# A change to a kernel

A Trainium2 kernel in Tile for eight cores. Each change is traced through the code before it is run; then its result is given, and at the end why.

## The inputs

From the reference program:

~~~python
D_MODEL = 1024
BATCH = 1
SEQ = 512
DEPTH = 2
D_BRANCH = 512
D_MIX = 3 * D_BRANCH
A_HEADS = 4
A_QK_DIM = 64
A_V_DIM = 2 * A_QK_DIM
A_QK_COLS = A_HEADS * 2 * A_QK_DIM
A_V_COLS = A_HEADS * A_V_DIM
B_HEADS = 4
B_QK_DIM = 64
B_V_DIM = 128
B_QK_COLS = B_HEADS * B_QK_DIM
B_V_COLS = B_HEADS * B_V_DIM
RET_CHUNK = 128
ROPE_BASE = 10000.0
C_GROUPS = 4
C_GROUP_DIM = D_BRANCH // C_GROUPS
POOL_WINDOWS = (2, 4, 8, 16)
NUM_BUCKETS = 32
MAX_DISTANCE = 128
Q_BLOCK = 128
EPS = 1e-6
COLUMN_SIZES = (A_QK_COLS, A_QK_COLS, A_V_COLS, D_BRANCH,
                B_QK_COLS, B_QK_COLS, B_V_COLS, D_BRANCH,
                D_BRANCH, D_BRANCH)
D_IN = 2 * A_QK_COLS + A_V_COLS + 2 * B_QK_COLS + B_V_COLS + 4 * D_BRANCH
kernel_name = "hybrid_diffattn_retention_pool_encoder"
_drawn_inputs = setup_float32
def setup_float32(seed: int = 0) -> dict:
    key = jax.random.key(0)
    ks = jax.random.split(key, 11)
    x = jax.random.normal(ks[0], (BATCH, SEQ, D_MODEL), jnp.float32)
    norm_w = 1.0 + 0.05 * jax.random.normal(ks[1], (DEPTH, D_MODEL), jnp.float32)
    w_in = jax.random.normal(ks[2], (DEPTH, D_MODEL, D_IN), jnp.float32) * D_MODEL ** -0.5
    diff_lambda = 0.1 * jax.random.normal(ks[3], (DEPTH, 4, A_QK_DIM), jnp.float32)
    diff_subln_w = 1.0 + 0.05 * jax.random.normal(ks[4], (DEPTH, A_V_DIM), jnp.float32)
    e = jnp.stack([5.0 + jnp.arange(B_HEADS, dtype=jnp.float32),
                   5.5 + jnp.arange(B_HEADS, dtype=jnp.float32)])
    ret_decay_logit = (jnp.log(jnp.power(2.0, e) - 1.0)[None]
                       + 0.05 * jax.random.normal(ks[5], (DEPTH, 2, B_HEADS), jnp.float32))
    pool_w = jax.random.normal(ks[6], (DEPTH, C_GROUPS, C_GROUP_DIM, C_GROUP_DIM), jnp.float32) * C_GROUP_DIM ** -0.5
    pool_scale = 0.5 + 0.1 * jax.random.normal(ks[7], (DEPTH, D_BRANCH), jnp.float32)
    w_out = jax.random.normal(ks[8], (DEPTH, D_MIX, D_MODEL), jnp.float32) * D_MIX ** -0.5
    rel_bias = 0.1 * jax.random.normal(ks[9], (NUM_BUCKETS, A_HEADS), jnp.float32)
    final_norm_w = 1.0 + 0.05 * jax.random.normal(ks[10], (D_MODEL,), jnp.float32)
    return {'x': x, 'norm_w': norm_w, 'w_in': w_in, 'diff_lambda': diff_lambda,
            'diff_subln_w': diff_subln_w, 'ret_decay_logit': ret_decay_logit,
            'pool_w': pool_w, 'pool_scale': pool_scale, 'w_out': w_out,
            'rel_bias': rel_bias, 'final_norm_w': final_norm_w}
def setup_float32(seed=0):
    import zlib
    import numpy as np
    out = dict(_drawn_inputs(seed))
    spreads = {}
    factors = {'diff_lambda': 4.214, 'diff_subln_w': 3.336}
    for name, (base, spread) in spreads.items():
        noise = np.random.default_rng([zlib.crc32(name.encode()), seed]).standard_normal(out[name].shape)
        drawn = base * np.exp(spread * noise) if base else spread * noise
        out[name] = __import__('jax').numpy.asarray(drawn.astype(out[name].dtype))
    for name, factor in factors.items():
        out[name] = (out[name] * factor).astype(out[name].dtype)
    return out
def setup_inputs():
    return {k: jnp.asarray(v).astype(jnp.bfloat16) for k, v in setup_float32(0).items()}
~~~

## The kernel

This version passes the check below. Parts that the changes do not touch are left out, as marked.

~~~python
import math
import ml_dtypes
import numpy as np
from concourse import bass, mybir
from concourse.libnrt import (
    PhysicalAddress,
    get_dma_mask_from_physical,
    logical_to_physical_core_id,
)
from concourse.kernels.custom_comms.operand import DstId, remote_transfer
A = mybir.ActivationFunctionType
OP = mybir.AluOpType
AX = mybir.AxisListType
BF = mybir.dt.bfloat16
F32 = mybir.dt.float32
I16 = mybir.dt.int16
EPS = 1e-6
OFF = dict(aq=0, ak=512, av=1024, ag=1536, bq=2048, bk=2304, bv=2560, bg=3072, cu=3584, cg=4096)
def input_shard_spec():
    heads = ("core_b", "hbm")
    return {
        "x": (None, "core_a", None),
        "rel_bias": (None, heads),
        "pool_w": (None, heads, None, None),
        "pool_scale": (None, heads),
        "ret_decay_logit": (None, None, heads),
    }
def _bucket(d):
    half, exact = 16, 8
    n = np.abs(d)
    nf = np.maximum(n, 1).astype(np.float32)
    large = exact + (np.log(nf / np.float32(exact)) / np.float32(math.log(128 / exact))
                     * np.float32(half - exact)).astype(np.int32)
    large = np.minimum(large, half - 1)
    return np.where(d > 0, half, 0) + np.where(n < exact, n, large)
def _constants():
    bf = ml_dtypes.bfloat16
    eye = np.eye(128, dtype=np.float32)
    pair = (np.arange(128)[:, None] % 64 == np.arange(128)[None, :] % 64) * 0.125
    cc = np.concatenate([eye, eye[::-1], pair], 1)
    cb = np.zeros((8, 128, 1024), np.float32)
    for c in range(8):
        j, h = c % 4, c // 4
        w = (2, 4, 8, 16)[j]
        s = np.arange(256) + 256 * h
        lo = np.clip(s - w // 2, 0, 512)
        hi = np.clip(s + (w - w // 2), 0, 512)
        inv = 1.0 / (hi - lo)
        for b in range(4):
            base = 256 * h + 128 * b if b < 2 else 256 * (1 - h) + 128 * (b - 2)
            sp = np.arange(128)[:, None] + base
            cb[c, :, b * 256:(b + 1) * 256] = ((sp >= lo) & (sp < hi)) * inv - (sp == s)
    cf = np.zeros((2, 128, 259), np.float32)
    theta = 1.0 / (10000.0 ** np.linspace(0.0, 1.0, 32))
    for h in range(2):
# ... lines 56 to 65 left out
def _masks(ps, pds):
    n = len(pds)
    per = min(16 // n, 8)
    taken, out = 0, [0] * n
    order = sorted(range(n), key=lambda i: bin(get_dma_mask_from_physical(ps, pds[i])).count("1"))
    for i in order:
        free = get_dma_mask_from_physical(ps, pds[i]) & ~taken
        mine = [e for e in range(16) if free >> e & 1][:per]
        assert len(mine) == per
        out[i] = sum(1 << e for e in mine)
        taken |= out[i]
    return out
def _exchange(tc, cc, sem, sends, done):
    for arm in tc.SwitchCoreId([mybir.EngineType.Pool], n=512):
        r = arm.logical % 8
        todo = sends(r)
        pds = [logical_to_physical_core_id(arm.logical - r + d, arm.node_id_4, trn_type="TRN2") for d, _, _ in todo]
        transfers = []
        for pd, mask, (_, src, dst) in zip(pds, _masks(arm.pa.phys, pds), todo):
            pa = PhysicalAddress.from_phys(pd)
            transfers.append(remote_transfer(dst_ids=[DstId(rid=pa.rid, pnc=pa.pnc)], dma_engine_mask=mask,
                                             remote_sem=sem.sem, src=src, dst=dst))
        cc.remote_dma_fused(transfers, local_sem=done)
def kernel(tc, ins, outs):
    with tc.manual_schedule():
        _kernel(tc, ins, outs)
def _kernel(tc, ins, outs):
# ... lines 93 to 98 left out
    scr = nc.dram_tensor("bias_scr", [1, 1024], BF)
    with (tc.sbuf_pool(name="sbuf", bufs=1) as pool, tc.sbuf_pool(name="work", bufs=2) as work,
          tc.psum_pool(name="ps", bufs=4) as pp, tc.psum_pool(name="ps2", bufs=2) as pp2):
        def T(shape, dt, name):
            return pool.tile(shape, dt, name=name)
        def bank(name, dt=F32):
            n = 512 if dt == F32 else 1024
            return pp.tile([128, n], dt, name=name, tag="bank")
        def pair_bank(name):
            return pp2.tile([128, 2, 512], F32, name=name, tag="pair")
        pid = nc.sync.partition_id()
        j = nc.sync.snap(pid % 4)
        h = nc.sync.snap(pid // 4)
        PK = [T([128, 512], BF, f"pk{l}") for l in range(2)]
        PV = [[T([128, 384], BF, f"pv{l}{b}") for b in range(2)] for l in range(2)]
        MX0 = [T([128, 4, 256], BF, f"mx0{i}") for i in range(3)]
        MX1 = [T([128, 4, 64], BF, f"mx1{i}") for i in range(3)]
        XR1 = T([128, 8, 64], BF, "xr1t")
        XT1 = [T([128, 4, 256], BF, f"xt1{i}") for i in range(2)]
        ST = T([4, 256], F32, "st")
        OB = T([128, 8, 512], BF, "OB")
        shared = [t[:] for t in (*PK, *PV[0], *PV[1], *MX0, *MX1, *XT1, XR1, ST, OB)]
        xr = [T([128, 1024], BF, f"xr{b}") for b in range(2)]
        CC = T([128, 384], BF, "CC")
        PR = T([40, 128], BF, "PR")
# ... lines 124 to 143 left out
        nc.gpsimd.dma_start(out=PR[22:30, 0:64], in_=ins["diff_lambda"].rearrange("l a d -> (l a) d"))
        nc.gpsimd.dma_start(out=PR[32:40], in_=ins["final_norm_w"].rearrange("(k p) -> k p", p=128))
        W = [{n: T([128, 8, w], BF, f"W{n}{l}") for n, w in
              (("ak", 128), ("bk", 128), ("aq", 128), ("bq", 128), ("vu", 384), ("ag", 128), ("bg", 128), ("cg", 128))}
             for l in range(2)]
        def wload(l, name, tile=None, dst=0, width=128, ks=slice(0, 8)):
            src = ins["w_in"][l, :, bass.ds(j * width + OFF[name], width)].rearrange("(k p) f -> p k f", p=128)
            return nc.sync.dma_start(out=W[l][tile or name][:, ks, dst:dst + width], in_=src[:, ks])
        nc.sync.dma_start(out=oh_s[:], in_=oh_d[bass.ds(h, 1)].rearrange("o p f -> p (o f)"))
        wload(0, "ak")
        wload(0, "bk", width=64)
        CF = T([128, 259], F32, "CF")
        nc.sync.dma_start(out=CF[:], in_=cf_d[bass.ds(h, 1)].rearrange("o p f -> p (o f)"))
        wload(0, "aq")
        wload(0, "bq", width=64)
        ident = CC[:, 0:128]
        flip = CC[:, 128:256]
        dup = CC[:, 256:384]
        tab = CF[:, 0:256]
# ... lines 163 to 168 left out
        nc.vector.memset(OB[0:64], 0.0)
        def keep_warm(n, dst=None):
            dst = bank("wps")[:] if dst is None else dst
            for _ in range(n):
                nc.tensor.matmul(dst, warm[:, 0:128], warm[:, 0:dst.shape[1]], start=True, stop=True)
        keep_warm(7)
        gs = T([1, 1024], BF, "gs")
        gp = pair_bank("gp")
        for i in range(2):
            nc.tensor.matmul(gp[0:1, i], rb[:], oh_s[:, 512 * i:512 * i + 512], start=True, stop=True)
        da, db = T([128, 384], F32, "da"), T([128, 384], F32, "db")
# ... lines 180 to 198 left out
        TB = T([128, 2, 384], BF, "TB")
# ... lines 200 to 202 left out
        XT0 = T([128, 8, 256], BF, "xt0")
        tps = [bank("tp", BF), bank("tp", BF)]
        def transpose_x(b):
            for k in range(8):
                nc.tensor.transpose(tps[k // 4][:, 256 * (k % 4) + 128 * b:256 * (k % 4) + 128 * b + 128],
                                    xr[b][:, 128 * k:128 * k + 128], ident)
# ... lines 209 to 214 left out
                nc.vector.tensor_scalar(XT0[:, k], src, nwf[:, k:k + 1], 0.0, op0=OP.mult, op1=OP.add)
            else:
                nc.scalar.activation(XT0[:, k], src, A.Copy, scale=nwf[:, k:k + 1])
        def dupcols(l, n, eng):
            eng.tensor_copy(W[l][n][:, :, 64:96], W[l][n][:, :, 32:64])
            eng.tensor_copy(W[l][n][:, :, 96:128], W[l][n][:, :, 0:32])
        dupcols(0, "bk", nc.vector)
        nc.vector.tensor_scalar(da[:], dd[:], 0.0, 0.0, op0=OP.max, op1=OP.add)
        nc.vector.tensor_scalar(db[:], dd[:], -1.0, 0.0, op0=OP.mult, op1=OP.max)
        bulk = []
        def in_turn(dma, after=None):
            if len(bulk) >= 4:
                after = bulk[-4]
            if after is not None:
                tc.add_manual_dep(dma.ins, after.ins.name,
                                  mybir.DependencyInfo(mybir.DependencyClass.Sync, mybir.DependencyReason.DATA), reason="load order")
            bulk.append(dma)
        def gate_loads(l, after=None):
            for name in (("cu",) if l else ()) + ("bg", "cg", "ag"):
                to = W[l]["vu"][:, :, 256:384] if name == "cu" else W[l][name][:]
                src = ins["w_in"][l, :, bass.ds(j * 128 + OFF[name], 128)].rearrange("(k p) f -> p k f", p=128)
                for k in (0, 4):
                    in_turn(nc.sync.dma_start(out=to[:, k:k + 4], in_=src[:, k:k + 4]), after)
                    after = None
        gate_loads(0)
        CB = T([128, 1024], BF, "CB")
        in_turn(nc.sync.dma_start(out=CB[:], in_=cb_d[bass.ds(pid, 1)].rearrange("o p f -> p (o f)")))
        pw = T([128, 2, 128], BF, "pw")
        in_turn(nc.sync.dma_start(out=pw[:], in_=ins["pool_w"].rearrange("l o c d -> c (l o) d")))
        xc = T([128, 2, 256], BF, "xc")
        in_turn(nc.sync.dma_start(out=xc[:], in_=ins["x"][0, :, bass.ds(j * 256, 256)].rearrange("(b p) d -> p b d", p=128)))
        WO0 = T([128, 12, 256], BF, "WO0")
        for i in (2, 0, 1):
            in_turn(nc.sync.dma_start(out=WO0[:, 4 * i:4 * i + 4],
                                      in_=ins["w_out"][0, 512 * i:512 * i + 512, bass.ds(j * 256, 256)].rearrange("(k p) f -> p k f", p=128)))
        for name, tile, dst, width in (("ak", "ak", 0, 128), ("bk", "bk", 0, 64), ("aq", "aq", 0, 128), ("bq", "bq", 0, 64),
                                       ("av", "vu", 0, 128), ("bv", "vu", 128, 128)):
            src = ins["w_in"][1, :, bass.ds(j * width + OFF[name], width)].rearrange("(k p) f -> p k f", p=128)
            for k in range(0, 8, 4 if width == 128 else 8):
                e = k + (4 if width == 128 else 8)
                in_turn(nc.sync.dma_start(out=W[1][tile][:, k:e, dst:dst + width], in_=src[:, k:e]))
        DT = [T([128, 2, 384], F32, f"DT{l}") for l in range(2)]
        PT = T([128, 40], F32, "PT")
        nlam = T([128, 2], F32, "nlam")
        swl = T([128, 2], F32, "swl")
        lg = T([128, 2, 2], F32, "lg")
        lamp = T([64, 2, 2], F32, "lamp")
        lgo = T([128, 2, 2], F32, "lgo")
        def small_parameters():
            pr = bank("pr", BF)
            nc.tensor.transpose(pr[:, 0:40], PR[:, :], ident[0:40, 0:40])
            nc.vector.tensor_copy(PT[:], pr[:, 0:40])
            lv = PT[0:64, 22:30].rearrange("p (l a) -> p l a", l=2)
            nc.vector.tensor_mul(lamp[:], lv[:, :, 0::2], lv[:, :, 1::2])
        def lambdas():
            lps = bank("lps")
            nc.tensor.matmul(lps[:, 0:4], onesf[0:64, :], lamp[:].rearrange("p l a -> p (l a)"), start=True, stop=True)
            lame = T([128, 2, 2], F32, "lame")
            nc.scalar.activation(lame[:].rearrange("p l a -> p (l a)"), lps[:, 0:4], A.Exp)
            nc.gpsimd.tensor_sub(nlam[:], lame[:, :, 1], lame[:, :, 0])
            for l in range(2):
                li = 0.8 - 0.6 * math.exp(-0.3 * l)
                nc.gpsimd.tensor_scalar(nlam[:, l:l + 1], nlam[:, l:l + 1], -li, 0.0, op0=OP.add, op1=OP.add)
                nc.gpsimd.tensor_scalar(swl[:, l:l + 1], PT[:, 16 + l:17 + l], 1.0 - li, 0.0, op0=OP.mult, op1=OP.add)
        def decay_start(l):
            nc.gpsimd.tensor_scalar(DT[l][:, 0], db[:], lg[:, l, 1:2], 0.0, op0=OP.mult, op1=OP.add)
        def decay_tables(l):
            nc.vector.scalar_tensor_tensor(DT[l][:, 0], da[:], lg[:, l, 0:1], DT[l][:, 0], op0=OP.mult, op1=OP.add)
            nc.scalar.activation(DT[l][:, 0], DT[l][:, 0], A.Exp)
            nc.scalar.activation(DT[l][:, 1], dd[:], A.Exp, scale=lgo[:, l, 0:1], bias=lgo[:, l, 1:2])
# ... lines 285 to 288 left out
        def decay_parameters():
            nc.gpsimd.tensor_scalar(lg[:], dl[:], 0.0, 0.0, op0=OP.min, op1=OP.add)
            nc.gpsimd.tensor_sub(lg[:], lg[:], lgn[:])
            lsel = T([128, 2, 2], F32, "lsel")
            nc.gpsimd.tensor_mul(lsel[:], lg[:], CF[:, 257:259].unsqueeze(1).broadcast_to([128, 2, 2]))
            lown = T([128, 2], F32, "lown")
            nc.gpsimd.tensor_add(lown[:], lsel[:, :, 0], lsel[:, :, 1])
            nc.gpsimd.tensor_scalar(lgo[:, :, 0], lown[:], CF[:, 256:257], 0.0, op0=OP.mult, op1=OP.add)
            nc.gpsimd.tensor_scalar(lgo[:, :, 1], lown[:], 256.0, 0.0, op0=OP.mult, op1=OP.add)
        with tc.collective(replica_groups=[list(range(8))], shared_outs=shared, sems=20) as cc:
            S = list(cc.sems)
            def layer(l, xt, order, stats, send_mixed, hooks, also_send):
                Wl = W[l]
                EK = T([128, 512], BF, f"ek{l}")
                EV = [T([128, 384], BF, f"ev{l}{b}") for b in range(2)]
                def projT(dst, w, between=None):
                    for n, k in enumerate(order):
                        if n == 4 and between is not None:
                            between()
                        nc.tensor.matmul(dst, Wl[w][:, k], xt(k), start=n == 0, stop=n == 7)
                ka, kb = bank("ka"), bank("kb")
                scales = []
                projT(ka[:, 0:256], "ak", lambda: scales.extend(stats()))
                rb_, rc_, tabr = scales
                projT(kb[:, 0:256], "bk")
                def scaled(dst, src, c=1.0):
                    if rb_ is None:
                        nc.vector.tensor_scalar(dst, src, c, 0.0, op0=OP.mult, op1=OP.add)
                    else:
                        nc.vector.scalar_tensor_tensor(dst, src, c, rb_[:], op0=OP.mult, op1=OP.mult)
                scaled(EK[:, 0:256], ka[:, 0:256])
                hooks[3]()
                nc.vector.tensor_mul(EK[:, 256:512], kb[:, 0:256], tabr)
                _exchange(tc, cc, S[2 * l], lambda r: [(r ^ 4, EK[:], PK[l][:])], S[14])
                cc.wait_inc(S[2 * l], 8, acquire=[PK[l][:]])
                qp, qbp = bank("qp"), bank("qbp")
                projT(qp[:, 0:256], "aq")
                projT(qbp[:, 0:256], "bq")
                qa = T([128, 256], BF, "qa")
                scaled(qa[:], qp[:, 0:256], 0.125)
                qb0 = T([128, 256], BF, "qb0")
                nc.vector.tensor_mul(qb0[:], qbp[:, 0:256], tabr)
                hooks[0]()
                def vu_half(b):
                    pv = bank("pvp")
                    for n, k in enumerate(order):
                        nc.tensor.matmul(pv[:, 0:384], xt(k)[:, 128 * b:128 * b + 128], Wl["vu"][:, k], start=n == 0, stop=n == 7)
                    if rc_ is None:
                        nc.scalar.copy(EV[b][:], pv[:, 0:384])
                    else:
                        nc.scalar.activation(EV[b][:], pv[:, 0:384], A.Copy, scale=rc_[:, b:b + 1])
                def send_values(b):
                    sem = S[2 * l + 1] if b else S[17 + l]
                    _exchange(tc, cc, sem, lambda r: [(r ^ 4, EV[b][:], PV[l][b][:])], S[14])
                    cc.wait_inc(sem, 8, acquire=[PV[l][b][:]])
                KX, VX = (EK, PK[l]), (EV, PV[l])
                sds = [T([128, 2, 256], BF, f"sd{a}") for a in range(2)]
                sps = []
                def retention_scores(a):
                    sps.append(bank("sp"))
                    for s, b in enumerate((1, 0)):
                        nc.tensor.matmul(sps[a][:, 256 * s:256 * s + 256], KX[a][:, 256 + 128 * b:384 + 128 * b], qb[:], start=True, stop=True)
                def retention_decay(a):
                    d0 = DT[l][:, a, 0:256]
                    decay = bass.AP(tensor=d0.tensor, offset=d0.offset, ap=[list(d0.ap[0]), [128, 2], [1, 256]])
                    nc.vector.tensor_mul(sds[a][:], sps[a][:].rearrange("p (s q) -> p s q", s=2), decay)
                mx = T([128, 2, 2, 2], F32, "mx")
                l1 = [pair_bank("l1"), pair_bank("l1")]
                def logits(a):
                    for u in range(2):
                        for m in range(2):
                            nc.tensor.matmul(l1[u][:, m, 256 * a:256 * a + 256], flip, TB[:, a, 128 - 128 * u:384 - 128 * u],
                                             start=True, stop=False)
                        for m in range(2):
                            nc.tensor.matmul(l1[u][:, m, 256 * a:256 * a + 256], qa[64 * m:64 * m + 64, 128 * u:128 * u + 128],
                                             KX[a][64 * m:64 * m + 64, 0:256], start=False, stop=True)
                        nc.vector.reduce_max(mx[:, u, :, a], l1[u][:, :, 256 * a:256 * a + 256], axis=AX.X)
                        if a == 1:
                            nc.vector.tensor_reduce(nmx[:, u], mx[:, u], axis=AX.X, op=OP.max, negate=True)
                nmx = T([128, 2, 2], F32, "nmx")
                P = [T([128, 2, 512], BF, f"P{u}") for u in range(2)]
                sm = T([128, 2, 2], F32, "sm")
                D = [T([128, 2, 128], BF, f"D{u}") for u in range(2)]
                def softmax_exp(u):
                    for m in range(2):
                        nc.scalar.activation(P[u][:, m], l1[u][:, m], A.Exp, bias=nmx[:, u, m:m + 1], accum_out=sm[:, u, m:m + 1])
                aT = pair_bank("aT")
                aT4 = aT[:].rearrange("p a (b q) -> p (a b) q", b=2)
                aTs = T([128, 4, 256], BF, "aTs")
                def diagonals(u):
                    nc.vector.reciprocal(sm[:, u], sm[:, u])
                    nc.vector.tensor_mul(sm[:, u, 1:2], sm[:, u, 1:2], nlam[:, l:l + 1])
                    for m in range(2):
                        nc.vector.tensor_scalar(D[u][:, m], ident, sm[:, u, m:m + 1], 0.0, op0=OP.mult, op1=OP.add)
                def combine(u):
                    for kb_ in range(4):
                        for m in range(2):
                            nc.tensor.matmul(aT4[:, kb_, 128 * u:128 * u + 128], P[u][:, m, 128 * kb_:128 * kb_ + 128], D[u][:, m],
                                             start=m == 0, stop=m == 1)
                    nc.vector.tensor_copy(aTs[:, :, 128 * u:128 * u + 128], aT4[:, :, 128 * u:128 * u + 128])
                logits(0)
                qdp = bank("qdp")
                nc.tensor.matmul(qdp[:, 0:256], dup, qb0[:], start=True, stop=True)
                qb = T([128, 256], BF, "qb")
# ... lines 393 to 398 left out
                def gate(i, w):
                    gps[i] = bank(f"g{w}")
                    projT(gps[i][:, 0:256], w)
                def gate_act(i):
                    nc.scalar.activation(gn[:, i], gn[:, i], A.Exp, scale=-1.0)
                    nc.scalar.activation(gn[:, i], gn[:, i], A.Ln, bias=1.0)
                    nc.scalar.activation(gn[:, i], gn[:, i], A.Exp, scale=-1.0)
                def gate_evac(i):
                    scaled(g[:, i], gps[i][:, 0:256])
                    nc.vector.tensor_scalar(gn[:, i], g[:, i], -44.0, 0.0, op0=OP.max, op1=OP.add)
                    gate_act(i)
                vu_half(0)
                send_values(0)
# ... lines 412 to 424 left out
                gate_evac(2)
                combine(1)
                pc = bank("pc")
                for b in range(4):
                    nc.tensor.matmul(pc[:, 0:256], VX[b // 2][b % 2][:, 256:384], CB[:, 256 * b:256 * b + 256], start=b == 0, stop=b == 3)
                pcs = T([128, 256], BF, "pcs")
                nc.vector.tensor_copy(pcs[:], pc[:, 0:256])
                gate(0, "ag")
# ... lines 433 to 472 left out
            def quad(r):
                return [r - r % 4 + i for i in range(4)]
            def sender(first, dst):
                def send(br, mix):
                    _exchange(tc, cc, S[first + br], lambda r: [(d, mix[:], dst[br][:, r % 4]) for d in quad(r)], S[14])
                    cc.wait_inc(S[first + br], 16, acquire=[dst[br][:]])
                return send
            def nothing():
                pass
            layer(0, lambda k: XT0[:, k], range(8), lambda: (None, None, tab), sender(4, MX0),
                  (lambda: (decay_parameters(), decay_start(0), small_parameters()), lambda: (lambdas(), decay_tables(0)), nothing, lambda: dupcols(0, "bq", nc.vector)), nothing)
            for n in ("bk", "bq"):
                dupcols(1, n, nc.gpsimd)
            decay_start(1)
            decay_tables(1)
            xo = [bank("xo0"), bank("xo1")]
            for d in range(2):
# ... lines 490 to 504 left out
            def send_input(d):
                _exchange(tc, cc, S[7 + d], lambda r: [(q, xb[d][:], XT1[d][:, r % 4]) for q in quad(r)], S[14])
                cc.wait_inc(S[7 + d], 16, acquire=[XT1[d][:]])
# ... lines 508 to 515 left out
            _exchange(tc, cc, S[9], lambda r: [(d, sts[:], ST[r % 4:r % 4 + 1]) for d in quad(r)], S[14])
            cc.wait_inc(S[9], 16, acquire=[ST[:]])
            send_input(1)
            for d in range(2):
                moved = nc.vector.tensor_copy(xw[:, :, d], xo[d][:, 0:256].rearrange("p (i s) -> p i s", i=4))
            del bulk[:]
            gate_loads(1, moved)
            keep_warm(5)
            def stats1():
                rbp = bank("rbp")
                nc.tensor.matmul(rbp[:, 0:256], onesf[0:4, :], ST[:], start=True, stop=True)
                rb1 = T([128, 256], F32, "rb1")
                nc.scalar.activation(rb1[:], rbp[:, 0:256], A.Ln, bias=eps[:], scale=1.0 / 1024)
                nc.scalar.activation(rb1[:], rb1[:], A.Exp, scale=-0.5)
                rcp = bank("rcp")
                for b in range(2):
                    nc.tensor.matmul(rcp[:, b:b + 1], ST[:, 128 * b:128 * b + 128], onesf[0:4, 0:1], start=True, stop=True)
                rc1 = T([128, 2], F32, "rc1")
                nc.scalar.activation(rc1[:], rcp[:, 0:2], A.Ln, bias=eps[:], scale=1.0 / 1024)
                nc.scalar.activation(rc1[:], rc1[:], A.Exp, scale=-0.5)
                tabr = T([128, 256], F32, "tabr")
                nc.vector.tensor_mul(tabr[:], tab, rb1[:])
                return rb1, rc1, tabr[:]
            def send1(br, mix):
                _exchange(tc, cc, S[10 + br], lambda r: [(d, mix[:, 64 * i:64 * i + 64], MX1[br][:, r % 4]) for i, d in enumerate(quad(r))], S[14])
                cc.wait_inc(S[10 + br], 16, acquire=[MX1[br][:]])
            def send_residual():
                _exchange(tc, cc, S[15], lambda r: [(d, xw[:, i], XR1[:, 2 * (r % 4):2 * (r % 4) + 2]) for i, d in enumerate(quad(r))], S[14])
                cc.wait_inc(S[15], 16, acquire=[XR1[:]])
            WO1 = T([128, 12, 1024], BF, "WO1")
            def last_weights():
                for i in range(8, 20):
                    k = i % 12
                    in_turn(nc.sync.dma_start(out=WO1[:, k], in_=ins["w_out"][1, 128 * k:128 * k + 128]))
            layer(1, lambda k: XT1[k % 2][:, k // 2], (0, 2, 4, 6, 1, 3, 5, 7), stats1, send1,
                  (last_weights, nothing, nothing, nothing), send_residual)
            fo = [bank("fo0"), bank("fo1")]
            for k in range(8):
                nc.tensor.matmul(fo[k // 4][:, 64 * (k % 4):64 * (k % 4) + 64], ident, XR1[:, k],
# ... lines 555 to 562 left out
            fsq = T([128, 8, 64], BF, "fsq")
            fow = T([128, 8, 64], BF, "fow")
            part = [fo[d][:, 0:256].rearrange("p (k r) -> p k r", k=4) for d in range(2)]
            for e in range(2):
                nc.scalar.activation(fsq[:, 4 * e:4 * e + 4], part[e], A.Square)
                d = 1 - e
                nc.vector.tensor_mul(fow[:, 4 * d:4 * d + 4], part[d], PT[:, 32 + 4 * d:36 + 4 * d].unsqueeze(2).broadcast_to([128, 4, 64]))
            fps = bank("fps")
            ftp = [bank(f"ftp{c}", BF) for c in range(2)]
# ... lines 572 to 584 left out
            for arm in tc.SwitchCoreId([mybir.EngineType.Pool], n=512):
                r = arm.logical % 8
                pa = PhysicalAddress.from_phys(logical_to_physical_core_id(arm.logical - r, arm.node_id_4, trn_type="TRN2"))
                eng = [e for e in range(16) if get_dma_mask_from_physical(arm.pa.phys, pa.phys) >> e & 1][-8:]
                for p, sem in ((0, 13), (32, 19)):
                    cc.remote_dma_fused([remote_transfer(dst_ids=[DstId(rid=pa.rid, pnc=pa.pnc)], dma_engine_mask=sum(1 << e for e in eng),
                                                         remote_sem=S[sem].sem, src=fin[p:p + 32], dst=OB[p:p + 32, r])], local_sem=S[14])
                if r == 0:
                    cc.wait_inc(S[13], 64, acquire=[OB[0:32]])
                    cc.wait_inc(S[19], 64, acquire=[OB[32:64]])
            cc.remote_dma_broadcast_einops(OB[64:128], fin[64:128], remote_sem=S[16], repeat="R p f -> S p R f")
            cc.wait_inc(S[16], 16, acquire=[OB[64:128]])
            cc.wait_inc(S[14], 10 * 16 + 8 * 8, acquire_for_writing=[fin[:]], block_collective=True)
        ov = outs[0][0].rearrange("(h j p) (c f) -> c h p j f", h=2, j=4, c=2)
        for c, p, n in ((0, 0, 32), (0, 32, 32), (1, 0, 64)):
            for hh in range(2):
                eng = nc.sync if hh == 0 else nc.scalar
                eng.dma_start(out=ov[c, hh, p:p + n], in_=OB[64 * c + p:64 * c + p + n, 4 * hh:4 * hh + 4])
~~~

## The check

Each version is built for the chip and then run in the instruction-level simulator with its race detector on. The run must end, and the outputs must be finite and agree with the reference within bounds. A version can fail by a data race, a semaphore race, a deadlock, NaN or inf, wrong values, a read of memory that it has not written, or a refusal by the build. The simulator fills memory that was never written with NaN and refuses most reads of bytes that still belong to an earlier tile. Tile gives a tile its slot at its first write; tiles of one tag take their slots in the order in which the code first writes them, while other ready work may be reordered; a deadlock over slots is found when the kernel is built.

## Change 1, to the kernel above

~~~diff
--- before.py
+++ after.py
@@ -38,7 +38,7 @@
     eye = np.eye(128, dtype=np.float32)
     pair = (np.arange(128)[:, None] % 64 == np.arange(128)[None, :] % 64) * 0.125
     cc = np.concatenate([eye, eye[::-1], pair], 1)
-    cb = np.zeros((8, 128, 1024), np.float32)
+    cb = np.zeros((8, 128, 320), np.float32)
     for c in range(8):
         j, h = c % 4, c // 4
         w = (2, 4, 8, 16)[j]
@@ -46,10 +46,12 @@
         lo = np.clip(s - w // 2, 0, 512)
         hi = np.clip(s + (w - w // 2), 0, 512)
         inv = 1.0 / (hi - lo)
-        for b in range(4):
+        at = 0
+        for b, first, n in ((0, 0, 144), (1, 112, 144), (2, 240, 16), (3, 0, 16)):
             base = 256 * h + 128 * b if b < 2 else 256 * (1 - h) + 128 * (b - 2)
             sp = np.arange(128)[:, None] + base
-            cb[c, :, b * 256:(b + 1) * 256] = ((sp >= lo) & (sp < hi)) * inv - (sp == s)
+            cb[c, :, at:at + n] = (((sp >= lo) & (sp < hi)) * inv - (sp == s))[:, first:first + n]
+            at += n
     cf = np.zeros((2, 128, 259), np.float32)
     theta = 1.0 / (10000.0 ** np.linspace(0.0, 1.0, 32))
     for h in range(2):
@@ -109,7 +111,7 @@
         pid = nc.sync.partition_id()
         j = nc.sync.snap(pid % 4)
         h = nc.sync.snap(pid // 4)
-        PK = [T([128, 512], BF, f"pk{l}") for l in range(2)]
+        PK = [[T([128, 256], BF, f"pk{l}{i}") for i in range(2)] for l in range(2)]
         PV = [[T([128, 384], BF, f"pv{l}{b}") for b in range(2)] for l in range(2)]
         MX0 = [T([128, 4, 256], BF, f"mx0{i}") for i in range(3)]
         MX1 = [T([128, 4, 64], BF, f"mx1{i}") for i in range(3)]
@@ -117,7 +119,7 @@
         XT1 = [T([128, 4, 256], BF, f"xt1{i}") for i in range(2)]
         ST = T([4, 256], F32, "st")
         OB = T([128, 8, 512], BF, "OB")
-        shared = [t[:] for t in (*PK, *PV[0], *PV[1], *MX0, *MX1, *XT1, XR1, ST, OB)]
+        shared = [t[:] for t in (*PK[0], *PK[1], *PV[0], *PV[1], *MX0, *MX1, *XT1, XR1, ST, OB)]
         xr = [T([128, 1024], BF, f"xr{b}") for b in range(2)]
         CC = T([128, 384], BF, "CC")
         PR = T([40, 128], BF, "PR")
@@ -144,18 +146,18 @@
         nc.gpsimd.dma_start(out=PR[22:30, 0:64], in_=ins["diff_lambda"].rearrange("l a d -> (l a) d"))
         nc.gpsimd.dma_start(out=PR[32:40], in_=ins["final_norm_w"].rearrange("(k p) -> k p", p=128))
         W = [{n: T([128, 8, w], BF, f"W{n}{l}") for n, w in
-              (("ak", 128), ("bk", 128), ("aq", 128), ("bq", 128), ("vu", 384), ("ag", 128), ("bg", 128), ("cg", 128))}
+              (("ak", 128), ("bkq", 128), ("aq", 128), ("vu", 384), ("ag", 128), ("bg", 128), ("cg", 128))}
              for l in range(2)]
         def wload(l, name, tile=None, dst=0, width=128, ks=slice(0, 8)):
             src = ins["w_in"][l, :, bass.ds(j * width + OFF[name], width)].rearrange("(k p) f -> p k f", p=128)
             return nc.sync.dma_start(out=W[l][tile or name][:, ks, dst:dst + width], in_=src[:, ks])
         nc.sync.dma_start(out=oh_s[:], in_=oh_d[bass.ds(h, 1)].rearrange("o p f -> p (o f)"))
         wload(0, "ak")
-        wload(0, "bk", width=64)
+        wload(0, "bk", "bkq", 0, 64)
+        wload(0, "bq", "bkq", 64, 64)
         CF = T([128, 259], F32, "CF")
         nc.sync.dma_start(out=CF[:], in_=cf_d[bass.ds(h, 1)].rearrange("o p f -> p (o f)"))
         wload(0, "aq")
-        wload(0, "bq", width=64)
         ident = CC[:, 0:128]
         flip = CC[:, 128:256]
         dup = CC[:, 256:384]
@@ -171,6 +173,11 @@
             dst = bank("wps")[:] if dst is None else dst
             for _ in range(n):
                 nc.tensor.matmul(dst, warm[:, 0:128], warm[:, 0:dst.shape[1]], start=True, stop=True)
+        DKQ = T([128, 2, 128], BF, "DKQ")
+        pick = ident.rearrange("p (a d) -> p a d", a=2)
+        nc.gpsimd.tensor_copy(DKQ[:, :, 0:64], pick)
+        nc.gpsimd.tensor_copy(DKQ[:, :, 64:96], pick[:, :, 32:64])
+        nc.gpsimd.tensor_copy(DKQ[:, :, 96:128], pick[:, :, 0:32])
         keep_warm(7)
         gs = T([1, 1024], BF, "gs")
         gp = pair_bank("gp")
@@ -215,12 +222,9 @@
                 nc.vector.tensor_scalar(XT0[:, k], src, nwf[:, k:k + 1], 0.0, op0=OP.mult, op1=OP.add)
             else:
                 nc.scalar.activation(XT0[:, k], src, A.Copy, scale=nwf[:, k:k + 1])
-        def dupcols(l, n, eng):
-            eng.tensor_copy(W[l][n][:, :, 64:96], W[l][n][:, :, 32:64])
-            eng.tensor_copy(W[l][n][:, :, 96:128], W[l][n][:, :, 0:32])
-        dupcols(0, "bk", nc.vector)
         nc.vector.tensor_scalar(da[:], dd[:], 0.0, 0.0, op0=OP.max, op1=OP.add)
         nc.vector.tensor_scalar(db[:], dd[:], -1.0, 0.0, op0=OP.mult, op1=OP.max)
+        BANDS = ((0, 0, 0, 144, 0), (0, 1, 112, 144, 144), (1, 0, 240, 16, 288), (1, 1, 0, 16, 304))
         bulk = []
         def in_turn(dma, after=None):
             if len(bulk) >= 4:
@@ -237,7 +241,7 @@
                     in_turn(nc.sync.dma_start(out=to[:, k:k + 4], in_=src[:, k:k + 4]), after)
                     after = None
         gate_loads(0)
-        CB = T([128, 1024], BF, "CB")
+        CB = T([128, 320], BF, "CB")
         in_turn(nc.sync.dma_start(out=CB[:], in_=cb_d[bass.ds(pid, 1)].rearrange("o p f -> p (o f)")))
         pw = T([128, 2, 128], BF, "pw")
         in_turn(nc.sync.dma_start(out=pw[:], in_=ins["pool_w"].rearrange("l o c d -> c (l o) d")))
@@ -247,12 +251,14 @@
         for i in (2, 0, 1):
             in_turn(nc.sync.dma_start(out=WO0[:, 4 * i:4 * i + 4],
                                       in_=ins["w_out"][0, 512 * i:512 * i + 512, bass.ds(j * 256, 256)].rearrange("(k p) f -> p k f", p=128)))
-        for name, tile, dst, width in (("ak", "ak", 0, 128), ("bk", "bk", 0, 64), ("aq", "aq", 0, 128), ("bq", "bq", 0, 64),
-                                       ("av", "vu", 0, 128), ("bv", "vu", 128, 128)):
-            src = ins["w_in"][1, :, bass.ds(j * width + OFF[name], width)].rearrange("(k p) f -> p k f", p=128)
-            for k in range(0, 8, 4 if width == 128 else 8):
-                e = k + (4 if width == 128 else 8)
-                in_turn(nc.sync.dma_start(out=W[1][tile][:, k:e, dst:dst + width], in_=src[:, k:e]))
+        def second_loads(names, after=None):
+            for name, tile, dst, width in names:
+                src = ins["w_in"][1, :, bass.ds(j * width + OFF[name], width)].rearrange("(k p) f -> p k f", p=128)
+                for k in range(0, 8, 4 if width == 128 else 8):
+                    e = k + (4 if width == 128 else 8)
+                    in_turn(nc.sync.dma_start(out=W[1][tile][:, k:e, dst:dst + width], in_=src[:, k:e]), after)
+                    after = None
+        second_loads((("ak", "ak", 0, 128), ("bk", "bkq", 0, 64), ("bq", "bkq", 64, 64), ("aq", "aq", 0, 128)))
         DT = [T([128, 2, 384], F32, f"DT{l}") for l in range(2)]
         PT = T([128, 40], F32, "PT")
         nlam = T([128, 2], F32, "nlam")
@@ -277,7 +283,7 @@
                 nc.gpsimd.tensor_scalar(nlam[:, l:l + 1], nlam[:, l:l + 1], -li, 0.0, op0=OP.add, op1=OP.add)
                 nc.gpsimd.tensor_scalar(swl[:, l:l + 1], PT[:, 16 + l:17 + l], 1.0 - li, 0.0, op0=OP.mult, op1=OP.add)
         def decay_start(l):
-            nc.gpsimd.tensor_scalar(DT[l][:, 0], db[:], lg[:, l, 1:2], 0.0, op0=OP.mult, op1=OP.add)
+            return nc.gpsimd.tensor_scalar(DT[l][:, 0], db[:], lg[:, l, 1:2], 0.0, op0=OP.mult, op1=OP.add)
         def decay_tables(l):
             nc.vector.scalar_tensor_tensor(DT[l][:, 0], da[:], lg[:, l, 0:1], DT[l][:, 0], op0=OP.mult, op1=OP.add)
             nc.scalar.activation(DT[l][:, 0], DT[l][:, 0], A.Exp)
@@ -295,39 +301,58 @@
             nc.gpsimd.tensor_add(lown[:], lsel[:, :, 0], lsel[:, :, 1])
             nc.gpsimd.tensor_scalar(lgo[:, :, 0], lown[:], CF[:, 256:257], 0.0, op0=OP.mult, op1=OP.add)
             nc.gpsimd.tensor_scalar(lgo[:, :, 1], lown[:], 256.0, 0.0, op0=OP.mult, op1=OP.add)
-        with tc.collective(replica_groups=[list(range(8))], shared_outs=shared, sems=20) as cc:
+        BT = [T([128, 512], BF, f"BT{u}") for u in range(2)]
+        def bias_tables():
+            for u in range(2):
+                bt = bank("bt")
+                for a in range(2):
+                    nc.tensor.matmul(bt[:, 256 * a:256 * a + 256], flip, TB[:, a, 128 - 128 * u:384 - 128 * u], start=True, stop=True)
+                nc.scalar.copy(BT[u][:], bt[:])
+        with tc.collective(replica_groups=[list(range(8))], shared_outs=shared, sems=22) as cc:
             S = list(cc.sems)
             def layer(l, xt, order, stats, send_mixed, hooks, also_send):
                 Wl = W[l]
-                EK = T([128, 512], BF, f"ek{l}")
+                EK = [T([128, 256], BF, f"ek{l}{i}") for i in range(2)]
                 EV = [T([128, 384], BF, f"ev{l}{b}") for b in range(2)]
-                def projT(dst, w, between=None):
-                    for n, k in enumerate(order):
-                        if n == 4 and between is not None:
-                            between()
+                def projT(dst, w, ns=range(8)):
+                    for n in ns:
+                        k = order[n]
                         nc.tensor.matmul(dst, Wl[w][:, k], xt(k), start=n == 0, stop=n == 7)
-                ka, kb = bank("ka"), bank("kb")
-                scales = []
-                projT(ka[:, 0:256], "ak", lambda: scales.extend(stats()))
-                rb_, rc_, tabr = scales
-                projT(kb[:, 0:256], "bk")
+                ka, kq, qp = bank("ka"), bank("kq"), bank("qp")
+                todo = ((ka, "ak"), (kq, "bkq"), (qp, "aq"))
+                if l == 0:
+                    for dst, w in todo:
+                        projT(dst[:, 0:256], w)
+                    rb_, rc_ = stats()
+                else:
+                    for dst, w in todo[:2]:
+                        projT(dst[:, 0:256], w, range(4))
+                    rb_, rc_ = stats()
+                    projT(qp[:, 0:256], "aq", range(4))
+                    for dst, w in todo:
+                        projT(dst[:, 0:256], w, range(4, 8))
                 def scaled(dst, src, c=1.0):
                     if rb_ is None:
                         nc.vector.tensor_scalar(dst, src, c, 0.0, op0=OP.mult, op1=OP.add)
                     else:
                         nc.vector.scalar_tensor_tensor(dst, src, c, rb_[:], op0=OP.mult, op1=OP.mult)
-                scaled(EK[:, 0:256], ka[:, 0:256])
-                hooks[3]()
-                nc.vector.tensor_mul(EK[:, 256:512], kb[:, 0:256], tabr)
-                _exchange(tc, cc, S[2 * l], lambda r: [(r ^ 4, EK[:], PK[l][:])], S[14])
-                cc.wait_inc(S[2 * l], 8, acquire=[PK[l][:]])
-                qp, qbp = bank("qp"), bank("qbp")
-                projT(qp[:, 0:256], "aq")
-                projT(qbp[:, 0:256], "bq")
+                def send_keys(i):
+                    sem = S[20 + l] if i else S[2 * l]
+                    _exchange(tc, cc, sem, lambda r: [(r ^ 4, EK[i][:], PK[l][i][:])], S[14])
+                    cc.wait_inc(sem, 8, acquire=[PK[l][i][:]])
+                scaled(EK[0][:], ka[:, 0:256])
+                send_keys(0)
+                kqs = T([128, 256], BF, "kqs")
+                scaled(kqs[:], kq[:, 0:256])
                 qa = T([128, 256], BF, "qa")
                 scaled(qa[:], qp[:, 0:256], 0.125)
+                kd, qd = bank("kd"), bank("qd")
+                nc.tensor.matmul(kd[:, 0:256], DKQ[:, 0], kqs[:], start=True, stop=True)
+                nc.tensor.matmul(qd[:, 0:256], DKQ[:, 1], kqs[:], start=True, stop=True)
+                nc.vector.tensor_mul(EK[1][:], kd[:, 0:256], tab)
+                send_keys(1)
                 qb0 = T([128, 256], BF, "qb0")
-                nc.vector.tensor_mul(qb0[:], qbp[:, 0:256], tabr)
+                nc.vector.tensor_mul(qb0[:], qd[:, 0:256], tab)
                 hooks[0]()
                 def vu_half(b):
                     pv = bank("pvp")
@@ -347,7 +372,7 @@
                 def retention_scores(a):
                     sps.append(bank("sp"))
                     for s, b in enumerate((1, 0)):
-                        nc.tensor.matmul(sps[a][:, 256 * s:256 * s + 256], KX[a][:, 256 + 128 * b:384 + 128 * b], qb[:], start=True, stop=True)
+                        nc.tensor.matmul(sps[a][:, 256 * s:256 * s + 256], KX[a][1][:, 128 * b:128 * b + 128], qb[:], start=True, stop=True)
                 def retention_decay(a):
                     d0 = DT[l][:, a, 0:256]
                     decay = bass.AP(tensor=d0.tensor, offset=d0.offset, ap=[list(d0.ap[0]), [128, 2], [1, 256]])
@@ -357,21 +382,22 @@
                 def logits(a):
                     for u in range(2):
                         for m in range(2):
-                            nc.tensor.matmul(l1[u][:, m, 256 * a:256 * a + 256], flip, TB[:, a, 128 - 128 * u:384 - 128 * u],
-                                             start=True, stop=False)
+                            nc.tensor.matmul(l1[u][:, m, 256 * a:256 * a + 256], qa[64 * m:64 * m + 64, 128 * u:128 * u + 128],
+                                             KX[a][0][64 * m:64 * m + 64], start=True, stop=True)
                         for m in range(2):
-                            nc.tensor.matmul(l1[u][:, m, 256 * a:256 * a + 256], qa[64 * m:64 * m + 64, 128 * u:128 * u + 128],
-                                             KX[a][64 * m:64 * m + 64, 0:256], start=False, stop=True)
-                        nc.vector.reduce_max(mx[:, u, :, a], l1[u][:, :, 256 * a:256 * a + 256], axis=AX.X)
+                            nc.vector.tensor_tensor_reduce(lo[u][:, m, 256 * a:256 * a + 256], l1[u][:, m, 256 * a:256 * a + 256],
+                                                           BT[u][:, 256 * a:256 * a + 256], 1.0, mx[:, u, m, 0:1] if a else -3.0e38,
+                                                           op0=OP.add, op1=OP.max, accum_out=mx[:, u, m, a:a + 1])
                         if a == 1:
-                            nc.vector.tensor_reduce(nmx[:, u], mx[:, u], axis=AX.X, op=OP.max, negate=True)
+                            nc.vector.tensor_scalar(nmx[:, u], mx[:, u, :, 1], -1.0, 0.0, op0=OP.mult, op1=OP.add)
+                lo = [T([128, 2, 512], F32, f"lo{u}") for u in range(2)]
                 nmx = T([128, 2, 2], F32, "nmx")
                 P = [T([128, 2, 512], BF, f"P{u}") for u in range(2)]
                 sm = T([128, 2, 2], F32, "sm")
                 D = [T([128, 2, 128], BF, f"D{u}") for u in range(2)]
                 def softmax_exp(u):
                     for m in range(2):
-                        nc.scalar.activation(P[u][:, m], l1[u][:, m], A.Exp, bias=nmx[:, u, m:m + 1], accum_out=sm[:, u, m:m + 1])
+                        nc.scalar.activation(P[u][:, m], lo[u][:, m], A.Exp, bias=nmx[:, u, m:m + 1], accum_out=sm[:, u, m:m + 1])
                 aT = pair_bank("aT")
                 aT4 = aT[:].rearrange("p a (b q) -> p (a b) q", b=2)
                 aTs = T([128, 4, 256], BF, "aTs")
@@ -386,6 +412,8 @@
                             nc.tensor.matmul(aT4[:, kb_, 128 * u:128 * u + 128], P[u][:, m, 128 * kb_:128 * kb_ + 128], D[u][:, m],
                                              start=m == 0, stop=m == 1)
                     nc.vector.tensor_copy(aTs[:, :, 128 * u:128 * u + 128], aT4[:, :, 128 * u:128 * u + 128])
+                if l == 0:
+                    bias_tables()
                 logits(0)
                 qdp = bank("qdp")
                 nc.tensor.matmul(qdp[:, 0:256], dup, qb0[:], start=True, stop=True)
@@ -400,12 +428,15 @@
                     gps[i] = bank(f"g{w}")
                     projT(gps[i][:, 0:256], w)
                 def gate_act(i):
-                    nc.scalar.activation(gn[:, i], gn[:, i], A.Exp, scale=-1.0)
+                    nc.scalar.activation(gn[:, i], g[:, i], A.Exp, scale=-1.0)
                     nc.scalar.activation(gn[:, i], gn[:, i], A.Ln, bias=1.0)
                     nc.scalar.activation(gn[:, i], gn[:, i], A.Exp, scale=-1.0)
                 def gate_evac(i):
-                    scaled(g[:, i], gps[i][:, 0:256])
-                    nc.vector.tensor_scalar(gn[:, i], g[:, i], -44.0, 0.0, op0=OP.max, op1=OP.add)
+                    if rb_ is None:
+                        nc.vector.tensor_scalar(g[:, i], gps[i][:, 0:256], -44.0, 0.0, op0=OP.max, op1=OP.add)
+                    else:
+                        nc.vector.tensor_mul(g[:, i], gps[i][:, 0:256], rb_[:])
+                        nc.vector.tensor_scalar(g[:, i], g[:, i], -44.0, 0.0, op0=OP.max, op1=OP.add)
                     gate_act(i)
                 vu_half(0)
                 send_values(0)
@@ -425,8 +456,9 @@
                 gate_evac(2)
                 combine(1)
                 pc = bank("pc")
-                for b in range(4):
-                    nc.tensor.matmul(pc[:, 0:256], VX[b // 2][b % 2][:, 256:384], CB[:, 256 * b:256 * b + 256], start=b == 0, stop=b == 3)
+                for a, b, lo, n, at in BANDS:
+                    nc.tensor.matmul(pc[:, lo:lo + n], VX[a][b][:, 256:384], CB[:, at:at + n], start=at == 0, stop=at == 304,
+                                     skip_group_check=True)
                 pcs = T([128, 256], BF, "pcs")
                 nc.vector.tensor_copy(pcs[:], pc[:, 0:256])
                 gate(0, "ag")
@@ -479,11 +511,9 @@
                 return send
             def nothing():
                 pass
-            layer(0, lambda k: XT0[:, k], range(8), lambda: (None, None, tab), sender(4, MX0),
-                  (lambda: (decay_parameters(), decay_start(0), small_parameters()), lambda: (lambdas(), decay_tables(0)), nothing, lambda: dupcols(0, "bq", nc.vector)), nothing)
-            for n in ("bk", "bq"):
-                dupcols(1, n, nc.gpsimd)
-            decay_start(1)
+            layer(0, lambda k: XT0[:, k], range(8), lambda: (None, None), sender(4, MX0),
+                  (lambda: (decay_parameters(), decay_start(0), small_parameters()), lambda: (lambdas(), decay_tables(0)), nothing), nothing)
+            second_loads((("av", "vu", 0, 128), ("bv", "vu", 128, 128)), decay_start(1))
             decay_tables(1)
             xo = [bank("xo0"), bank("xo1")]
             for d in range(2):
@@ -522,20 +552,18 @@
             gate_loads(1, moved)
             keep_warm(5)
             def stats1():
-                rbp = bank("rbp")
+                rst = pair_bank("rst")
+                rbp, rcp = rst[:, 0], rst[:, 1]
                 nc.tensor.matmul(rbp[:, 0:256], onesf[0:4, :], ST[:], start=True, stop=True)
                 rb1 = T([128, 256], F32, "rb1")
                 nc.scalar.activation(rb1[:], rbp[:, 0:256], A.Ln, bias=eps[:], scale=1.0 / 1024)
                 nc.scalar.activation(rb1[:], rb1[:], A.Exp, scale=-0.5)
-                rcp = bank("rcp")
                 for b in range(2):
                     nc.tensor.matmul(rcp[:, b:b + 1], ST[:, 128 * b:128 * b + 128], onesf[0:4, 0:1], start=True, stop=True)
                 rc1 = T([128, 2], F32, "rc1")
                 nc.scalar.activation(rc1[:], rcp[:, 0:2], A.Ln, bias=eps[:], scale=1.0 / 1024)
                 nc.scalar.activation(rc1[:], rc1[:], A.Exp, scale=-0.5)
-                tabr = T([128, 256], F32, "tabr")
-                nc.vector.tensor_mul(tabr[:], tab, rb1[:])
-                return rb1, rc1, tabr[:]
+                return rb1, rc1
             def send1(br, mix):
                 _exchange(tc, cc, S[10 + br], lambda r: [(d, mix[:, 64 * i:64 * i + 64], MX1[br][:, r % 4]) for i, d in enumerate(quad(r))], S[14])
                 cc.wait_inc(S[10 + br], 16, acquire=[MX1[br][:]])
@@ -548,7 +576,7 @@
                     k = i % 12
                     in_turn(nc.sync.dma_start(out=WO1[:, k], in_=ins["w_out"][1, 128 * k:128 * k + 128]))
             layer(1, lambda k: XT1[k % 2][:, k // 2], (0, 2, 4, 6, 1, 3, 5, 7), stats1, send1,
-                  (last_weights, nothing, nothing, nothing), send_residual)
+                  (last_weights, nothing, nothing), send_residual)
             fo = [bank("fo0"), bank("fo1")]
             for k in range(8):
                 nc.tensor.matmul(fo[k // 4][:, 64 * (k % 4):64 * (k % 4) + 64], ident, XR1[:, k],
@@ -563,9 +591,8 @@
             fsq = T([128, 8, 64], BF, "fsq")
             fow = T([128, 8, 64], BF, "fow")
             part = [fo[d][:, 0:256].rearrange("p (k r) -> p k r", k=4) for d in range(2)]
-            for e in range(2):
-                nc.scalar.activation(fsq[:, 4 * e:4 * e + 4], part[e], A.Square)
-                d = 1 - e
+            for d in range(2):
+                nc.scalar.activation(fsq[:, 4 * d:4 * d + 4], part[d], A.Square)
                 nc.vector.tensor_mul(fow[:, 4 * d:4 * d + 4], part[d], PT[:, 32 + 4 * d:36 + 4 * d].unsqueeze(2).broadcast_to([128, 4, 64]))
             fps = bank("fps")
             ftp = [bank(f"ftp{c}", BF) for c in range(2)]
@@ -586,17 +613,17 @@
                 r = arm.logical % 8
                 pa = PhysicalAddress.from_phys(logical_to_physical_core_id(arm.logical - r, arm.node_id_4, trn_type="TRN2"))
                 eng = [e for e in range(16) if get_dma_mask_from_physical(arm.pa.phys, pa.phys) >> e & 1][-8:]
-                for p, sem in ((0, 13), (32, 19)):
-                    cc.remote_dma_fused([remote_transfer(dst_ids=[DstId(rid=pa.rid, pnc=pa.pnc)], dma_engine_mask=sum(1 << e for e in eng),
-                                                         remote_sem=S[sem].sem, src=fin[p:p + 32], dst=OB[p:p + 32, r])], local_sem=S[14])
+                cc.remote_dma_fused([remote_transfer(dst_ids=[DstId(rid=pa.rid, pnc=pa.pnc)], dma_engine_mask=sum(1 << e for e in eng),
+                                                     remote_sem=S[13 if r < 4 else 19].sem, src=fin[0:64], dst=OB[0:64, r])], local_sem=S[14])
                 if r == 0:
-                    cc.wait_inc(S[13], 64, acquire=[OB[0:32]])
-                    cc.wait_inc(S[19], 64, acquire=[OB[32:64]])
+                    cc.wait_inc(S[13], 32, acquire=[OB[0:64, 0:4]])
+                    cc.wait_inc(S[19], 32, acquire=[OB[0:64, 4:8]])
             cc.remote_dma_broadcast_einops(OB[64:128], fin[64:128], remote_sem=S[16], repeat="R p f -> S p R f")
             cc.wait_inc(S[16], 16, acquire=[OB[64:128]])
-            cc.wait_inc(S[14], 10 * 16 + 8 * 8, acquire_for_writing=[fin[:]], block_collective=True)
+            cc.wait_inc(S[14], 10 * 16 + 9 * 8, acquire_for_writing=[fin[:]], block_collective=True)
         ov = outs[0][0].rearrange("(h j p) (c f) -> c h p j f", h=2, j=4, c=2)
-        for c, p, n in ((0, 0, 32), (0, 32, 32), (1, 0, 64)):
-            for hh in range(2):
-                eng = nc.sync if hh == 0 else nc.scalar
-                eng.dma_start(out=ov[c, hh, p:p + n], in_=OB[64 * c + p:64 * c + p + n, 4 * hh:4 * hh + 4])
+        nc.sync.dma_start(out=ov[0, 0, :, 0], in_=fin[0:64])
+        nc.scalar.dma_start(out=ov[1, 0, :, 0], in_=fin[64:128])
+        for c in range(2):
+            nc.sync.dma_start(out=ov[c, 0, :, 1:4], in_=OB[64 * c:64 * c + 64, 1:4])
+            nc.scalar.dma_start(out=ov[c, 1], in_=OB[64 * c:64 * c + 64, 4:8])
~~~

### Trace

1. The diff, hunk by hunk.
 - `_constants`: `cb` shrinks from 1024 to 320 columns, four bands.
 - `PK` becomes two [128, 256] tiles per layer, and `shared` lists them.
 - `W`: "bk" and "bq" merge into "bkq". `DKQ` is new, built on Pool. `dupcols` goes.
 - `BANDS`, `CB` and `second_loads` are new or resized. `decay_start` returns its instruction.
 - `BT` and `bias_tables` are new. `sems` goes to 22.
 - `layer`: `EK` splits, `projT` takes `ns`, `send_keys`, `kqs`, `kd` and `qd` appear. `logits` uses `tensor_tensor_reduce` into `lo`.
 - Gates clamp `g`. `pc` is accumulated in bands. `stats1` uses one pair tile.
 - `fsq` loop order, gather to core 0, S[14] total and output DMAs change.

2. Bands. Widths 144+144+16+16 = 320, offsets 0, 144, 288, 304, equal to `BANDS`. The largest window is 16, so sp touches s from sp-7 to sp+8. Own block 0 (0..127) reaches s ≤ 135, inside 0..143. Block 1 starts at s = 121, inside 112..255. For h=0 the other half's first block (256..383) reaches s ≥ 249, inside 240..255, and its second block contributes nothing. For h=1 block 3 (128..255) reaches s ≤ 263, local 7, inside 0..15, while block 2 contributes nothing. Every nonzero is kept. The declaration of `cb_d` is left out and is not judged.

3. Does banded accumulation into `pc` add correctly? The first matmul, `start=at == 0`, clears the bank's bits and writes columns 0..143. The second has no start: 112..143 add, 144..255 find clear bits and overwrite. The third adds at 240..255, the fourth at 0..15. The Trainium skill's PSUM page states exactly this per-column rule, over the full bank on the quadrants written. All 256 columns read by `pcs` are written.

4. The loop variable `lo` in `for a, b, lo, n, at in BANDS` rebinds the list `lo` that `logits` and `softmax_exp` close over. Does a later call see an integer? `combine(1)` precedes the loop and reads P[1], which `softmax_exp(1)` writes, so that call and both `logits` calls come before it. Layer 1 runs in a fresh scope. The rebinding is harmless.

5. `DKQ`. `pick[p, a, d]` is ident[p, 64a+d]. Output rows 0..63 of `kd` are kqs rows 0..63, rows 64..95 are 32..63, rows 96..127 are 0..31: the same order as the removed `dupcols`. `qd` does it for rows 64..127. `Wbkq` gets columns 0..63 from bk and 64..127 from bq, both layers, so kqs has that layout. The three column ranges of DKQ are covered. SBUF to SBUF copies are legal on Pool. The load of `CC` is left out; its tile is made well before this point. The extra bf16 rounding of `kqs` is one rounding, and the selection itself is exact.

6. Scaling. Layer 1 multiplies `kqs` by `rb_` and then both products by `tab`; formerly `tabr` was tab times rb1. Same value. Layer 0 has no scale in either version.

7. Banks of tag "bank", four slots: ka, kq, qp, kd, qd. `kd` takes the fourth slot; `qd` needs ka's, freed by `scaled(EK[0][:], ...)`, which depends on no later PE work. In layer 1, xo0 and xo1 are emptied by DVE copies that precede the layer. `rst` sits in tag "pair", released by the ACT reads before `l1` is needed; `aT` then takes an `l1` slot, released by the reduces. Three projection groups interleave in layer 1, but in separate banks, so no start clears another's bits. No slot cycle appears. `order[n]` works for the range and for the tuple.

8. `logits`. Each matmul is start and stop by itself; m=0 and m=1 use row tiles 0 and 64 in different banks, so the row-tile collision does not arise. The a=1 start clears bits, not columns 0..255. BT is written for both u before `logits(0)`; it is a permutation of bf16 TB, hence exact. The reduce takes one PSUM input, one SBUF input and an SBUF pointer scalar, all from partition 0: legal by the one-PSUM-input rule. At a=0 the seed is -3.0e38, finite in fp32; at a=1 it is the earlier maximum, so `mx[..., 1]` covers all 512 columns and `nmx` negates it. `lo` columns 0..255 and 256..511 are written before Exp reads 512. The acceptance of a pointer as this seed is builder behaviour not shown.

9. Semaphores. S[20], S[21] carry the second key halves: indices within 22, used by nothing else. One destination gives `per = 8`, and the waits are 8. S[14]: four key sends, four value sends, one final send = 9 × 8. Ten four-way sends (six mixed, two input, one stats, one residual) × 16 = 160. This equals `10 * 16 + 9 * 8`. S[13] receives ranks 0..3, 4 × 8 = 32; S[19] ranks 4..7, 32. The acquired columns 0:4 and 4:8 match.

10. Output. `ov[0, 0, :, 0]` is [64, 512], matching `fin[0:64]`; on core 0 that is rank 0's block. The remainder is columns 1:4 with h=0 and 4:8 with h=1, disjoint. Other ranks read OB[0:64], zeroed by the memset, and OB[64:128] from the broadcast, so nothing is unwritten. `fin` is only read after its writers.

11. `second_loads(..., decay_start(1))`: `in_turn` replaces `after` by `bulk[-4]` once four loads exist, so the intended dependency is dropped. Is a hazard left? W[1]["vu"] has no earlier reader or writer of columns 0..255, and layer 1 reads follow the DMA. Only timing is affected.

12. The `fsq` loop now puts ACT and DVE on the same bank `fo[d]`. Read against read collides on the chip by the PSUM page. Both are accesses of one tile, and Tile's bank tracker serializes any same-bank pair of two engines in a tensor, so an order exists; it costs overlap only.

13. Gates. `gate_act` reads `g`, clamped at -44, where formerly `gn` held that clamp; exp(44) is about 1.3e19, finite. The clamped g times its sigmoid is near 0, as before. Added SBUF is 8192+2048+512+512 bytes, removed 4096+1408+1024, net 4736 bytes per partition; the total cannot be formed with lines left out, and the visible tiles stay far below the limit.

14. Weighing: no certain fault was met. The riskiest new access is the same-bank ACT and DVE read in the `fsq` loop, closed by the per-bank serialization on `fo[d]`. Next are the seeded reduce, which rests on the builder, and `skip_group_check`. The forecast is a pass.

Verdict before the run: it passes the check (chance of passing: 77 in 100).

### Result

The version passed the check.

## Why change 1 passed

A near version deadlocked:

~~~text
concourse.bass_interp.DeadlockException: Deadlock detected!
 Core 5 deadlocked waiting for Sem97 (barrier_Pool_Activation_PE_DVE_SP_release), sem=0 is_ge 1 in instruction I-22452
 Core 5 deadlocked waiting for Sem97 (barrier_Pool_Activation_PE_DVE_SP_release), sem=0 is_ge 1 in instruction I-22454
~~~

From that version to this one:

~~~diff
--- before.py
+++ after.py
@@ -621,5 +621,5 @@
             cc.remote_dma_broadcast_einops(OB[64:128], fin[64:128], remote_sem=S[16], repeat="R p f -> S p R f")
             cc.wait_inc(S[16], 16, acquire=[OB[64:128]])
-            cc.wait_inc(S[14], 10 * 16 + 10 * 8, acquire_for_writing=[fin[:]], block_collective=True)
+            cc.wait_inc(S[14], 10 * 16 + 9 * 8, acquire_for_writing=[fin[:]], block_collective=True)
         ov = outs[0][0].rearrange("(h j p) (c f) -> c h p j f", h=2, j=4, c=2)
         nc.sync.dma_start(out=ov[0, 0, :, 0], in_=fin[0:64])
~~~

The place where the change could most easily have broken is the running total on S[14]. `send_keys` runs twice per layer, so single-destination key sends go from two to four. The value sends stay at four. The final send to core 0 drops from two (the old `for p, sem in ((0, 13), (32, 19))`) to one. That is 4 + 4 + 1 = 9, where the kernel before the change had 2 + 4 + 2 = 8. `per = min(16 // n, 8)` gives 8 engines for one destination, and four destinations give 4 × 4 = 16. The ten four-way sends therefore add 160 and the nine singles 72, in all 232. `10 * 16 + 9 * 8` is 232.

The near version waited for 240, which is 8 more than the sends counted above add. A `cc.wait_inc` by default only announces a count and holds no engine; with `block_collective=True` it runs as a wait on Pool, so Pool would stay there for ever. The message shows core 5 waiting on `barrier_Pool_Activation_PE_DVE_SP_release`, at 0 and needing 1, in I-22452 and I-22454. This fits engines that wait at a barrier which Pool, held in its wait, never reaches; the message does not name the S[14] wait. The two versions differ in that line alone, so the constant decides the case.

The trace in hindsight. The forecast was right. Step 9 decided it: nine sends of 8 and ten of 16 make 232. Step 9 rests partly on left-out lines, since the second `send_values` call, the mixed sends and the calls of `send_input(0)` and `also_send` are not printed; the pass, and the near version's hang at 240, support its total. Step 7 lists the slots of tag "bank" without the two `bt` tiles of `bias_tables`. The pass settles the slot question for the build, and the seeded reduce and `skip_group_check` for the builder and simulator. Whether the ACT and DVE reads of `fo[d]` in step 12 behave on a chip is not run; the step rests on Tile's ordering.

To carry over. When a change splits or merges sends that share one local semaphore, recount every send on it with its increment (here 8 for one destination, 16 for four) and compare the sum with the blocking wait at the end.
